# Modulated transformer with two attention kinds, gated linear attention and gated feed-forward

A Trainium2 kernel in raw Bass, and a series of changes to it. Each change is traced through the code, then its result is given.

Python code appends instructions to five queues (PE, activation, DVE, pool and SP); `op` makes each instruction add 1 to its queue's semaphore and returns that count as a token, and `wait` turns a token into `wait_ge`. Weight slabs are loaded into three `raw` slots; the `mod` slabs are multiplied from `raw` into `M`, and the others are split into high and low parts in `wh` and `wl` and multiplied into the PSUM slots `S`. The attention loop pipelines items of one head and one query block: `qk` forms scores, `ex` the exponentials, `tr` transposes them, `av` multiplies by the values, and `join` with `take_out` adds the two parts and moves the result to `oa` or `ob`, while modulation sums fill spare slots. Later phases place new tensors over old ones at fixed offsets from `U`, so each first write must wait for the old tensor's last reader. The last feed-forward product leaves `xt`, which is normalised with `rs3` and `V_FIN` and sent to `out`.

## The inputs

The reference program's inputs, by name, type and shape:

~~~text
x: float32 [1, 1024, 1024]
c: float32 [1, 1024]
ctx: float32 [1, 256, 1024]
c_ctx: float32 [1024]
w_mod: float32 [1, 1024, 6144]
b_mod: float32 [1, 6144]
norm1_g: float32 [1, 1024]
w_in: float32 [1, 1024, 2304]
qn_a: float32 [1, 64]
kn_a: float32 [1, 64]
sink_a: float32 [1, 8]
qn_b: float32 [1, 64]
kn_b: float32 [1, 64]
rpb_b: float32 [1, 8, 15, 31]
on_a: float32 [1, 512]
on_b: float32 [1, 512]
w_out: float32 [1, 1024, 1024]
norm2_g: float32 [1, 1024]
w_gate: float32 [1, 1024, 2816]
w_up: float32 [1, 1024, 2816]
w_down: float32 [1, 2816, 1024]
mix_norm_w_2: float32 [1, 1024]
ffn_norm_w_2: float32 [1, 1024]
final_norm_w_2: float32 [1024]
gla_w_in_2: float32 [1, 1024, 3088]
gla_w_gate2_2: float32 [1, 16, 512]
gla_b_gate_2: float32 [1, 512]
gla_norm_w_2: float32 [1, 1024]
gla_w_out_2: float32 [1, 1024, 1024]
pool_w_2: float32 [0, 4, 256, 256]
pool_b_2: float32 [0, 4, 256]
pool_scale_2: float32 [0, 1024]
ssd_w_in_2: float32 [0, 1024, 5152]
ssd_conv_w_2: float32 [0, 4, 3072]
ssd_conv_b_2: float32 [0, 3072]
ssd_dt_bias_2: float32 [0, 32]
ssd_a_log_2: float32 [0, 32]
ssd_d_2: float32 [0, 32]
ssd_norm_w_2: float32 [0, 2048]
ssd_w_out_2: float32 [0, 2048, 1024]
sb_w_qkv_2: float32 [0, 1024, 3072]
sb_w_out_2: float32 [0, 1024, 1024]
ffn_w_up_2: float32 [1, 1024, 5632]
ffn_conv_w_2: float32 [1, 3, 5632]
ffn_conv_b_2: float32 [1, 5632]
ffn_w_down_2: float32 [1, 2816, 1024]
~~~

## The kernel

This version passes the check below. Parts that the changes do not touch are left out, as marked.

~~~python
from contextlib import ExitStack
import numpy as np
import concourse.bass as bass
from concourse import mybir
F = mybir.dt.float32
R = mybir.dt.float32r
BF = mybir.dt.bfloat16
ALU = mybir.AluOpType
ACT = mybir.ActivationFunctionType
AX = mybir.AxisListType.X
KB = 1024
BIG = 1.0e30
C_ID, C_ONE, C_BLK, C_PERM, C_SUF, C_DV, C_ML, C_MR = [128 * i for i in range(8)]
C_IND = 1024
C_EPS = 1026
C_N = 1032
V_BMOD, V_N1, V_QA, V_KA, V_QB, V_KB, V_ONA, V_ONB = 0, 48, 56, 57, 58, 59, 60, 64
V_N2, V_MIX, V_FFN, V_FIN, V_GLN, V_CW, V_CB = 68, 76, 84, 92, 100, 108, 240
V_N = 288
M_MOD, M_CMOD, M_G1, M_GC, M_QA, M_QB, M_G2, M_RAW = 0, 48, 64, 72, 80, 81, 82, 96
M_N = 144
DNG = [5, 5, 4, 4, 4]
NPM = 6
NH = 22
# ... lines 25 to 28 left out
    def ffn(gu, dn):
        out, h = [], 0
        order = ffn_order()
        for kind, a in order:
            if kind == "gu":
                out += [(gu + "g", a), (gu + "u", a)]
            else:
                out += [(dn, a * 8 + m) for m in range(8)]
        return out
# ... lines 38 to 43 left out
def ffn_order():
    order, done, start = [], 0, 0
    for g, n in enumerate(DNG):
        while done < min(start + n + 1, NH):
            order.append(("gu", done))
            done += 1
        order.append(("dn", g))
        start += n
    return order
def ln_table():
    return lambda e: e.preload_act_table_set("natural_log")
def activation(*a, **k):
    return lambda e: e.activation(*a, **k)
def matmul(*a, **k):
    return lambda e: e.matmul(*a, **k)
def memset(*a, **k):
    return lambda e: e.memset(*a, **k)
def reciprocal(*a, **k):
    return lambda e: e.reciprocal(*a, **k)
def scalar_tensor_tensor(*a, **k):
    return lambda e: e.scalar_tensor_tensor(*a, **k)
def tensor_copy(*a, **k):
    return lambda e: e.tensor_copy(*a, **k)
def tensor_reduce(*a, **k):
    return lambda e: e.tensor_reduce(*a, **k)
def tensor_scalar(*a, **k):
    return lambda e: e.tensor_scalar(*a, **k)
def tensor_tensor(*a, **k):
    return lambda e: e.tensor_tensor(*a, **k)
def tensor_tensor_reduce(*a, **k):
    return lambda e: e.tensor_tensor_reduce(*a, **k)
def transpose(*a, **k):
    return lambda e: e.transpose(*a, **k)
def build(nc, T, out):
    B0 = 16512
    names = {}
    def at(name, off, shape, dt):
        return nc.alloc_sbuf_tensor_at(name, shape, dt, offset=off)
# ... lines 82 to 98 left out
    A_RAW, A_W = o, o + 12 * KB
# ... lines 100 to 102 left out
    AH = o
    hh = at("hh", o, [128, 8, 1024], R); o += 32 * KB
    hl = at("hl", o, [128, 8, 1024], R); o += 32 * KB
    U = o
    with ExitStack() as ctx:
        sem = lambda n: ctx.enter_context(nc.semaphore(n))
        S = [ctx.enter_context(nc.psum_tensor(f"S{i}", [128, 1024], F)) for i in range(3)]
        M = [ctx.enter_context(nc.psum_tensor(f"M{i}", [128, 512], F)) for i in range(2)]
        class Queue:
            def __init__(self, name):
                self.name, self.sem, self.n, self.items, self.seen = name, sem("s_" + name), 0, [], {}
            def wait(self, *toks):
                for s, v in toks:
                    if self.seen.get(s.name, 0) < v:
                        self.seen[s.name] = v
                        self.items.append(lambda e, s=s, v=v: e.wait_ge(s, v))
            def run(self, f, *toks):
                self.wait(*toks)
                self.items.append(f)
            def op(self, f, *toks):
                self.wait(*toks)
                self.n += 1
                self.items.append(lambda e: f(e).then_inc(self.sem, 1))
                return (self.sem, self.n)
        pe, act, dve, pool, sp = (Queue(n) for n in ("pe", "act", "dve", "pool", "sp"))
        def load(s, n, dst, src, *toks):
            sp.run(lambda e: e.dma_start(dst, src).then_inc(s, 16), *toks)
            return (s, 16 * n)
        class Ring:
            def __init__(self, n):
                self.n, self.i, self.readers, self.held = n, 0, [()] * n, None
            def take(self):
                if self.i % self.n == self.held:
                    self.i += 1
                k = self.i % self.n
                self.i += 1
                return k, self.readers[k]
        slots = Ring(3)
        mslot = Ring(2)
        plan = slab_plan()
        s_raw = [sem(f"s_raw{i}") for i in range(3)]
        raw_free, w_free = {}, {}
        loaded, split = {}, {}
        cur = {"load": 0, "split": 0, "w": 0}
        raw_gate, w_gate = [], []
        def src_of(kind, m):
            if kind == "mod":
                return T["w_mod0"][m], 1024
            if kind in ("d1", "d2"):
                g = m // 8
                k0, k = sum(DNG[:g]), DNG[g]
                return T["w_" + kind][m % 8][:, 128 * k0:128 * (k0 + k)], 128 * k
            return T["w_" + kind][m], 1024
        def load_slab():
            i = cur["load"]
            if i >= (len(plan) if raw_gate else NPM + 18):
                return
            cur["load"] += 1
            src, n = src_of(*plan[i])
            j = i % 3
            loaded[i] = load(s_raw[j], i // 3 + 1, raw[:, j, 0:n], src, *(raw_free[i - 3] if i >= 3 else ()), *raw_gate)
        def split_slab():
            i = cur["split"]
            if i >= len(plan):
                return
            cur["split"] += 1
            if plan[i][0] == "mod":
                return
            n, j, k = src_of(*plan[i])[1], i % 3, cur["w"] % 2
            free = w_free.get(cur["w"] - 2, ()) + tuple(w_gate)
            cur["w"] += 1
            h = wh[:, k, :, :].rearrange("p a b -> p (a b)")[:, 0:n]
            l = wl[:, k, :, :].rearrange("p a b -> p (a b)")[:, 0:n]
            r = raw[:, j, 0:n]
            a = act.op(activation(h, r, ACT.Copy), loaded[i], *free)
            b = pool.op(tensor_tensor(l, r, h.bitcast(F), ALU.subtract), a, loaded[i], *free)
            raw_free[i] = (a, b)
            split[i] = (k, cur["w"] - 1, (a, b))
            load_slab()
        at_slab = {"i": 0, "done": 0, "hold": NPM + 18}
        def split_ahead():
            while cur["split"] < min(at_slab["done"] + 2, at_slab["hold"]):
                split_slab()
        def next_slab(kind):
            i = at_slab["i"]
            at_slab["i"] += 1
            assert plan[i][0] == kind, (plan[i], kind)
            return split[i]
        def slab_done(w_i, tok):
            w_free[w_i] = (tok,)
            at_slab["done"] += 1
            split_ahead()
        class Product:
            def __init__(self, kind, kt, mm, hi, lo, toks, ctx_act=None):
                self.k_, self.w_i, wt = next_slab(kind)
                self.kt, self.mm, self.hi, self.lo, self.toks, self.cx = kt, mm, hi, lo, toks, ctx_act
                self.j, free = slots.take()
                pe.wait(*wt, *free)
                if ctx_act is not None:
                    self.jc, cfree = mslot.take()
                    pe.wait(*cfree)
            def step(self, k, count=False):
# ... lines 205 to 220 left out
                return (pe.sem, pe.n)
        def gemm(kind, kt, mm, hi, lo, toks, fill=(), done=None, ctx_act=None):
            p = Product(kind, kt, mm, hi, lo, toks, ctx_act)
            fill = list(fill)
# ... lines 225 to 232 left out
            return (p.j, p.tok) if ctx_act is None else (p.j, p.jc, p.tok)
        def gemm_pair(kinds, mms, hi, lo, toks, ctx_act=None, fill=()):
            a = Product(kinds[0], 8, mms[0], hi, lo, toks, ctx_act)
            b = Product(kinds[1], 8, mms[1], hi, lo, toks, ctx_act)
            fill = list(fill)
            for k in range(8):
                a.step(k)
                if k < 4:
                    b.step(k)
                if fill:
                    fill.pop(0)()
            for k in range(4, 8):
                b.step(k)
            if ctx_act is not None:
                return (a.j, a.jc, a.tok), (b.j, b.jc, b.tok)
            return (a.j, a.tok), (b.j, b.tok)
        def all_of(toks):
            return tuple(x for t in toks for x in t)
# ... lines 251 to 254 left out
        ID = cst[:, C_ID:C_ID + 128]
        EPS = cst[:, C_EPS:C_EPS + 1]
        hch = at("hch", U, [128, 8, 256], R)
        hcl = at("hcl", U + 8 * KB, [128, 8, 256], R)
        P_QB, P_KA, P_KB, P_V = U, U + 16 * KB, U + 21 * KB, U + 41 * KB
        P_QA, P_CS = U + 66 * KB, U + 82 * KB
        P_SQ, P_RS, P_RP, P_VT = U + 90 * KB, U + 95 * KB, U + 100 * KB, U + 100 * KB
# ... lines 262 to 279 left out
        def mt_load(n):
            t_mt[n] = load(s_mt[n % 4], n // 4 + 1, mtl[:, n % 4, :], T["w_modT"][n], *mt_done.get(n - 4, ()))
# ... lines 282 to 299 left out
        def mt_sum(n):
            for i in range(2):
                c = (M_RAW, M_CMOD)[i] + NPM + n
                t = dve.op(tensor_tensor_reduce(mjk[:, :], mtl[:, n % 4, :], crow[:, i, :], 1.0, 0.0,
                           ALU.mult, ALU.add, mv[:, c:c + 1]), t_mt[n], t_crs, (dve.sem, dve.n))
            mt_done[n] = (t,)
# ... lines 306 to 331 left out
        for m in range(NPM):
            while cur["split"] <= m:
                split_slab()
            for k in range(8):
                f = (matmul(
                    M[jm][:, 2 * m:2 * m + 2], raw[:, m % 3, 128 * k:128 * k + 128], csl[:, 2 * k:2 * k + 2],
                    start=k == 0, stop=k == 7))
                pe.wait(loaded[m])
                if k == 7:
                    t = pe.op(f)
# ... lines 342 to 348 left out
        def xr(k, eng):
            t_xr[k] = eng.op(tensor_tensor(xw[:, k, :], xw[:, k, :], rs[:, :], ALU.mult), t_rs, t_xw[k])
# ... lines 351 to 499 left out
        pt = at("pt", AH + 11 * KB, [128, 2, 2, 7, 128], R)
        qs = at("qs", AH + 25 * KB, [128, 2, 1024], R)
        qx = at("qx", AH + 33 * KB, [128, 1024], R)
        kh = at("kh", AH + 41 * KB, [128, 2, 1280], R)
        kl = at("kl", AH + 51 * KB, [128, 2, 1280], R)
        osq = at("osq", AH + 37 * KB, [128, 512], F)
# ... lines 506 to 508 left out
        bt = at("bt", A_RAW, [128, 2, 1472], F)
        cb = at("cb", A_W, [128, 1024], F)
        mr = at("mr", A_W + 4 * KB, [128, 3, 1024], F)
        oa = at("oa", P_CS, [128, 8, 512], F)
        ob = at("ob", P_QA, [128, 8, 512], F)
        p1 = (st[nu - 1], *st["rs_free"], *free_sq[0], *free_vt[0], *free_rp[0])
        t_cb = load(sem("s_cb"), 1, cb[:, :], T["c_row"].to_broadcast([128, 1024]), *p1)
        t_sk = load(sem("s_sk"), 1, snk[:, 0:8], T["sink"].to_broadcast([128, 8]))
        t_cbs = act.op(activation(cb[:, :], cb[:, :], ACT.Silu), t_cb)
        t_snk = act.op(activation(snk[:, 8:16], snk[:, 0:8], ACT.Copy, scale=-1.0), t_sk)
        s_mr = [sem(f"s_mr{i}") for i in range(3)]
        mr_free, t_mods = {}, []
        def mod_load(n):
            if n < 32:
                st["mr", n] = load(s_mr[n % 3], n // 3 + 1, mr[:, n % 3, :], T["w_modT"][16 - NPM + n], *p1,
                                   *mr_free.get(n - 3, ()))
        def mod_col(n):
            r = mr[:, n % 3, :]
            t = pool.op(tensor_tensor(r, r, cb[:, :], ALU.mult), st["mr", n], t_cbs)
            return t
        def mod_half(n, half):
            r, c = slice(512 * half, 512 * half + 512), mv[:, M_RAW + 16 + n:M_RAW + 17 + n]
            t = dve.op(tensor_tensor_reduce(mr[:, n % 3, r], mr[:, n % 3, r], cb[:, r], 1.0, c if half else 0.0,
                       ALU.mult, ALU.add, c), st["mr", n], t_cbs, *st.get("mh", ()))
            st["mh"] = (t,)
            if half:
                mr_free[n] = (t,)
                t_mods.append(t)
                mod_load(n + 3)
        def mod_sum(n, t):
            r = mr[:, n % 3, :]
            t = act.op(activation(r, r, ACT.Copy, accum_out=mv[:, M_RAW + 16 + n:M_RAW + 17 + n]), t)
            mr_free[n] = (t,)
            t_mods.append(t)
            mod_load(n + 3)
        s_bt = [sem("s_bt0"), sem("s_bt1")]
        bt_free, t_bt = {}, {}
        def bias_table(h):
            t_bt[h] = load(s_bt[h % 2], h // 2 + 1, bt[:, h % 2, :], T["bias"][h], *p1, *bt_free.get(h - 2, ()))
        def bias_neg(h):
            t_bt[h] = act.op(activation(bt[:, h % 2, :], bt[:, h % 2, :], ACT.Copy, scale=-1.0), t_bt[h])
        heads = []
        for p in range(4):
# ... lines 552 to 558 left out
        for n, (kind, h, p) in enumerate(heads):
            for b in range(8):
                if kind == "a":
                    b0, b1 = max(b - 1, 0), min(b + 1, 7)
                    items.append((n, kind, h, p, b, 128 * b0, 128 * (b1 - b0 + 1)))
                else:
                    items.append((n, kind, h, p, b, start[b], size[b]))
        srd, ptr, pring, ptring = Ring(2), Ring(2), Ring(3), Ring(2)
        srd.readers = [slots.readers[0], slots.readers[1]]
        banks = [S[2][:, 0:512], S[2][:, 512:1024]]
        ptr.readers = [slots.readers[2], slots.readers[2]]
        oring, otr = Ring(2), Ring(2)
        oring.readers = [mslot.readers[0], mslot.readers[1]]
        it = {}
        q_rd, v_rd, t_qk, t_vh = {}, {}, {}, {}
        s_hd = [sem("s_hd0"), sem("s_hd1")]
        n_hd = [0, 0]
        def halves(n):
            return slice(64 * (n % 2), 64 * (n % 2) + 64), slice(64 - 64 * (n % 2), 128 - 64 * (n % 2))
        def prep_head(n):
            kind, h, p = heads[n]
            z = n % 2
            own, other = halves(n)
            src, u = (qa[:, p, :], 10 + p) if p < 4 else (qb[:, p - 4, :], 10 + p)
            free = q_rd.get(z, ())
            first = n < 2
            lo = dve if first else pool
            def hi(dst, src):
                if first:
                    return act.op(activation(dst, src, ACT.Copy), *t_ready[u], *p1, *free)
                return pool.op(tensor_copy(dst, src), *t_ready[u], *p1, *free, (pool.sem, pool.n))
            ta = hi(qs[own, z, :], src[own, :])
            tb = lo.op(tensor_tensor(qx[own, :], src[own, :], qs[own, z, :].bitcast(F), ALU.subtract),
                       ta, *t_ready[u], *p1, *free, (pool.sem, pool.n))
            n_hd[z] += 1
            t = load(s_hd[z], n_hd[z], qs[other, z, :].bitcast(F), qx[own, :].bitcast(F), tb)
            if n < 2 or kind == "b":
                k, u = (ka[:, :], 0) if kind == "a" else (kb[:, p - 4, :], p - 3)
                ta = hi(kh[own, z, :], k[own, :])
                tb = lo.op(tensor_tensor(kl[own, z, :], k[own, :], kh[own, z, :].bitcast(F), ALU.subtract),
                           ta, *t_ready[u], *p1, *free, (pool.sem, pool.n))
                load(s_hd[z], n_hd[z] + 1, kh[other, z, :].bitcast(F), kh[own, z, :].bitcast(F), ta)
                n_hd[z] += 2
                t = load(s_hd[z], n_hd[z], kl[other, z, :].bitcast(F), kl[own, z, :].bitcast(F), tb)
            t_qk[n] = (t, tb)
            if not first:
                pool.wait(tb)
        def keep_warm(n):
            bk, free = ptr.take()
            pe.wait(t_msk, *free)
            for _ in range(n):
                t = pe.op(matmul(banks[bk], idb[:, :], mlb[:, :].unsqueeze(1).to_broadcast([128, 4, 128]), start=True, stop=True))
            ptr.readers[bk] = (t,)
        def prep_v(n):
            z = n % 2
            c = 64 * n if n < 2 else 128 + 64 * (n - 8)
            u = 5 if n < 2 else 6 + (n - 8) // 2
            free = v_rd.get(z, ())
            v = vv[:, :, c:c + 64]
            h_, l_ = vh[:, z, :, 0:64], vh[:, z, :, 64:128]
            if n < 2:
                ta = act.op(activation(h_, v, ACT.Copy), *t_ready[u], *p1, *free)
            else:
                ta = pool.op(tensor_copy(h_, v), *t_ready[u], *p1, *free)
            tb = pool.op(tensor_tensor(l_, v, h_.bitcast(F), ALU.subtract), ta, *t_ready[u], *p1, *free)
            t_vh[z, n >= 8] = (ta, tb)
        def qk(i):
            n, kind, h, p, b, k0, L = items[i]
            s_, free = srd.take()
            D = S[s_]
            z = n % 2
            Q = qs[:, z, 128 * b:128 * b + 128]
            pe.wait(*free)
            if i >= 4:
                join(i - 4, s_)
            pe.wait(*t_qk[n], t_msk)
            w = 256 + L
            parts = [(0, 256, 1024, None)]
            n1 = min(256, L)
            if kind == "a":
                m = (256, mlb) if b > 0 else (384, mrb)
                parts.append((256, 256 + n1, k0, m))
                if L > 256:
                    parts.append((512, w, k0 + 256, (512, mrb)))
            else:
                parts += [(256, 512, k0, None), (512, w, k0 + 256, None)]
            for c0, c1, kc, m in parts:
                for x, K in enumerate((kh, kl)):
                    f = matmul(D[:, c0:c1], Q, K[:, z, kc:kc + c1 - c0], start=x == 0, stop=x == 1 and m is None)
                    if c1 == w and x == 1 and m is None:
                        t = pe.op(f)
                    else:
                        pe.run(f)
                if m is not None:
                    f = matmul(D[:, m[0]:m[0] + 128], idb[:, :], m[1][:, :], start=False, stop=True)
                    if c1 == w:
                        t = pe.op(f)
                    else:
                        pe.run(f)
            q_rd[z] = (t,)
            col = b + 8 * (n % 4)
            nm = nmx[:, col:col + 1]
            old = it.get(("col", col), ())
            it[i, "j"] = (take_out(i - 4, s_, t),) if i >= 4 else ()
            if kind == "a":
                t = dve.op(tensor_reduce(nm, D[:, 0:w], AX, ALU.min), t, *old)
                t = dve.op(tensor_scalar(nm, nm, snk[:, 8 + h:9 + h], None, ALU.min), t, t_snk)
            else:
                bc = bcol[b]
                t = dve.op(tensor_reduce(nm, D[:, 0:256], AX, ALU.min), t, *old)
                t = dve.op(tensor_tensor_reduce(D[:, 256:w], D[:, 256:w], bt[:, h % 2, bc:bc + L], 1.0, nm,
                           ALU.add, ALU.min, nm), t, t_bt[h])
                bt_free[h] = (t,)
            it[i] = (s_, w, t, col, old)
        def ex(i):
            s_, w, t, col, old = it[i]
            D, nm = S[s_], nmx[:, col:col + 1]
            pk, pfree = pring.take()
            t = act.op(activation(pp[:, pk, 0:w], D[:, 0:w], ACT.Exp, bias=nm, scale=-1.0,
                       accum_out=den[:, col:col + 1]), t, *pfree, *old)
            srd.readers[s_] = (t, *it[i, "j"])
            it[i] = (pk, t)
        def tr(i):
            n, kind, h, p, b, k0, L = items[i]
            pk, t = it[i]
            pe.wait(t)
            nt = (256 + L + 127) // 128
            tk, tfree = ptring.take()
            toks = []
            for half in range(2):
                tiles = list(range(4 * half, min(4 * half + 4, nt)))
                if not tiles:
                    continue
                bk, free = ptr.take()
                pe.wait(*free)
                for x in tiles:
                    f = transpose(banks[bk][:, 128 * (x - 4 * half):128 * (x - 4 * half) + 128],
                                  pp[:, pk, 128 * x:128 * x + 128], ID)
                    if x == tiles[-1]:
                        tp = pe.op(f)
                    else:
                        pe.run(f)
                pring.readers[pk] = (tp,)
                src = banks[bk][:, 0:128 * len(tiles)]
                H, Lo = (pt[:, tk, y, 4 * half:4 * half + len(tiles), :].rearrange("p a b -> p (a b)") for y in (0, 1))
                ta = act.op(activation(H, src, ACT.Copy), tp, *tfree)
                tb = dve.op(tensor_tensor(Lo, src, H.bitcast(F), ALU.subtract), tp, ta, *tfree)
                toks += [ta, tb]
                ptr.readers[bk] = (ta, tb)
            it[i, "t"] = (tk, toks, nt)
        def av(i):
            n, kind, h, p, b, k0, L = items[i]
            tk, toks, nt = it[i, "t"]
            ok, free = oring.take()
            pe.wait(*toks, *free, *t_vh[n % 2, kind == "b"])
            tiles = [8, 9] + [k0 // 128 + x for x in range(nt - 2)]
            for x, v in enumerate(tiles):
                f = matmul(M[ok][:, 0:256], vh[:, n % 2, v, :], pt[:, tk, :, x, :], start=x == 0, stop=x == nt - 1)
                if x == nt - 1:
                    t = pe.op(f)
                else:
                    pe.run(f)
            ptring.readers[tk] = (t,)
            v_rd[n % 2] = (t,)
            o_, ofree = otr.take()
            t = act.op(activation(ot[:, o_, :], M[ok][:, 0:256], ACT.Copy), t, *ofree, *p1)
            oring.readers[ok] = (t,)
            it[i, "o"] = (o_, t)
        def join(i, s_):
            o_, t = it[i, "o"]
            pe.wait(t, t_ii)
            pe.run(matmul(S[s_][:, 960:1024], ot[:, o_, 0:128], ii[:, :], start=True, stop=False))
            t = pe.op(matmul(S[s_][:, 960:1024], ot[:, o_, 128:256], ii[:, :], start=False, stop=True))
            otr.readers[o_] = (t,)
            return t
        def take_out(i, s_, t):
            n, kind, h, p, b, k0, L = items[i]
            buf = oa if kind == "a" else ob
            t = dve.op(tensor_copy(buf[:, b, 64 * h:64 * h + 64], S[s_][:, 960:1024]), t, *p1)
            if b % 4 == 3:
                c = 8 * (n % 4) + b - 3
                dst, dc, te = buf[:, b - 3:b + 1, 64 * h:64 * h + 64], den[:, c:c + 4], it[i][1]
                if kind == "a":
                    te = act.op(activation(dsn[:, c:c + 4], nmx[:, c:c + 4], ACT.Exp, bias=snk[:, h:h + 1]), te, t_sk)
                    te = dve.op(tensor_tensor(dc, dc, dsn[:, c:c + 4], ALU.add), te)
                r = dve.op(reciprocal(rdn[:, c:c + 4], dc), te, *it.get(("rdn", c), ()))
                R4 = rdn[:, c:c + 4].unsqueeze(2).to_broadcast([128, 4, 64])
                to = pool.op(tensor_tensor(dst, dst, R4, ALU.mult), t, r)
                it["rdn", c] = (to,)
                for x in range(4):
                    it["col", c + x] = (r,)
                it[kind, "o"] = to
            return t
        def out_square(n, b):
            c = 8 * n + b
            st["osq"] = act.op(activation(osq[:, :], (oa, ob)[n][:, b, :], ACT.Square, accum_out=oss[:, c:c + 1]),
                               it["ab"[n], "o"], *st.get("osq_t", ()), *p1)
            st["osq_t"] = (st["osq"],)
        def out_scale(n, b, eng):
            buf, c = (oa, ob)[n][:, b, :], 8 * n + b
            t_on[n, b] = eng.op(tensor_scalar(buf, buf, ors[:, c:c + 1], None, ALU.mult), st["or", n])
        def out_ln(n):
            o8 = slice(8 * n, 8 * n + 8)
            st["ln", n] = act.op(activation(ors[:, o8], oss[:, o8], ACT.Ln, bias=EPS, scale=1.0 / 512), st["osq"])
        def out_exp(n):
            o8 = slice(8 * n, 8 * n + 8)
            st["or", n] = act.op(activation(ors[:, o8], ors[:, o8], ACT.Exp, scale=-0.5), st["ln", n])
        t_on = {}
        t_ii = dve.op(tensor_tensor(ii[:, :], cst[:, C_ID:C_ID + 64], cst[:, C_ID + 64:C_ID + 128], ALU.add), *p1)
        t_pz = dve.op(memset(pp[:, :, 832:896], 0.0), *p1)
        pe.wait(t_pz)
        bias_table(0)
        bias_table(1)
        for n in range(3):
            mod_load(n)
        prep_head(0)
        prep_head(1)
        prep_v(0)
        prep_v(1)
        NI = len(items)
        keep_warm(60)
        for i in range(NI + 4):
            if i < NI:
                n, kind, h, p, b = items[i][:5]
                if kind == "b" and b == 0:
                    bias_neg(h)
                qk(i)
                if b == 7 and kind == "b" and h + 2 < 8:
                    bias_table(h + 2)
                if b == 1 and 1 <= n < 15:
                    prep_head(n + 1)
                if b == 2 and 7 <= n < 15:
                    prep_v(n + 1)
            if i >= NI:
                z, free = srd.take()
                pe.wait(*free)
                srd.readers[z] = (take_out(i - 4, z, join(i - 4, z)),)
            if 1 <= i < 4:
                keep_warm(8)
            if 1 <= i <= NI:
                tr(i - 1)
            if i < NI:
                ex(i)
            if 2 <= i < NI + 2:
                av(i - 2)
            if i >= 56 and i % 2 and i < 128:
                mod_half(i // 4, i // 2 % 2)
            elif i % 4 == 1 and i < 56:
                t_mc = mod_col(i // 4)
            elif i % 4 == 3 and i < 56:
                mod_sum(i // 4, t_mc)
            if 68 <= i < 76:
                out_square(0, i - 68)
            if i == 76:
                out_ln(0)
                out_exp(0)
            if i % 4 == 3 and 79 <= i < 111:
                out_scale(0, (i - 79) // 4, pool)
            if i == NI - 1:
                raw_gate.extend(bt_free[6] + bt_free[7])
                for _ in range(3):
                    load_slab()
            if i == NI:
                for b in range(4):
                    out_square(1, b)
        for b in range(4, 8):
            out_square(1, b)
        out_ln(1)
        w_gate.extend([t_mods[-1], t_cbs])
        at_slab["hold"] = len(plan)
        split_ahead()
        t = dve.op(tensor_tensor(mv[:, M_MOD + 16:M_MOD + 48], mv[:, M_RAW + 16:M_RAW + 48],
                   vec[:, V_BMOD + 16:V_BMOD + 48], ALU.add), t_mods[-1])
        t_mod = dve.op(scalar_tensor_tensor(mv[:, M_G2:M_G2 + 8], mv[:, M_MOD + 32:M_MOD + 40], 1.0,
                       vec[:, V_N2:V_N2 + 8], ALU.add, ALU.mult), t)
        xt = at("xt", U, [128, 8, 1024], F)
        x2 = at("x2", U + 32 * KB, [128, 1024], F)
        sqt = at("sqt", U + 36 * KB, [128, 2, 1024], F)
        rs2 = at("rs2", U + 44 * KB, [128, 1024], F)
        tt_ = at("tt_", U + 48 * KB, [128, 3, 1024], F)
        s_xt = [sem(f"s_xt{i}") for i in range(8)]
        att_done = (it["b", "o"], (pe.sem, pe.n))
        t_xt = [(load(s_xt[k], 1, xt[:, k, :], T["xT"][k][:, 0:1024], *att_done),) for k in range(8)]
        slots.readers = [srd.readers[0], srd.readers[1], ptr.readers[0] + ptr.readers[1]]
        mslot.readers = [oring.readers[0], oring.readers[1]]
        t_h = [()] * 8
        def turn(k):
            n, f_ = k // 4, k % 4
            buf, g = (oa, ob)[n], vec[:, V_ONA + k:V_ONA + k + 1]
            for half in range(2):
                j, free = mslot.take()
                pe.wait(*free)
                for b in range(4):
                    pe.wait(t_on[n, 4 * half + b])
                    f = transpose(M[j][:, 128 * b:128 * b + 128], buf[:, 4 * half + b, 128 * f_:128 * f_ + 128], ID)
                    if b == 3:
# ... lines 855 to 871 left out
        def square(k, tok, X):
            a, free = sqr.take()
            if k == 6:
                act.run(ln_table())
            t = act.op(activation(sqt[:, a, :], X[:, k, :], ACT.Square), *tok, *free, *x2s.get("ovl", ()))
            if k == 0:
                t = pool.op(tensor_copy(x2[:, :], sqt[:, a, :]), t, *x2s["free"])
            elif k < 7:
                t = pool.op(tensor_tensor(x2[:, :], x2[:, :], sqt[:, a, :], ALU.add), t, *x2s["tok"])
            else:
                x2s["last"] = (a, t)
            sqr.readers[a] = (t,)
            if k < 7:
                x2s["tok"] = (t,)
        def rstd(dst, free_dst=()):
            j, free = slots.take()
            one = cst[:, C_ONE:C_ONE + 128]
            a, t7 = x2s["last"]
            pe.wait(*free, *x2s["tok"])
            for c in (0, 512):
                pe.run(matmul(S[j][:, c:c + 512], one, x2[:, c:c + 512], start=True, stop=False))
            t = [pe.op(matmul(S[j][:, c:c + 512], one, sqt[:, a, c:c + 512], start=False, stop=True), t7)
                 for c in (0, 512)]
            x2s["free"] = sqr.readers[a] = (t[1],)
            for i, c in enumerate((0, 512)):
                t[i] = act.op(activation(dst[:, c:c + 512], S[j][:, c:c + 512], ACT.Ln, bias=EPS), t[i], *free_dst)
            slots.readers[j] = (t[1],)
            return act.op(activation(dst[:, :], dst[:, :], ACT.Exp, scale=-0.5), t[1])
        ttr = Ring(3)
        def normed(G, SH, toks):
            t_rs = rstd(rs2)
            out_, ys = [], {}
            def first(k):
                a, free = ttr.take()
                y = tt_[:, a, :]
                t = dve.op(scalar_tensor_tensor(y, xt[:, k, :], G[:, k:k + 1], rs2[:, :], ALU.mult, ALU.mult),
                           t_rs, *toks[k], *free)
                s = None if SH is None else SH[:, k:k + 1]
                if s is not None and k % 2:
                    t = act.op(activation(y, y, ACT.Identity, bias=s), t)
                if s is None or k % 2:
                    ta = act.op(activation(hh[:, k, :], y, ACT.Copy), t)
                else:
                    ta = act.op(activation(hh[:, k, :], y, ACT.Identity, bias=s), t)
                ys[k] = (a, y, s, ta)
            first(0)
            for k in range(8):
                if k < 7:
                    first(k + 1)
                a, y, s, ta = ys[k]
                h = hh[:, k, :].bitcast(F)
                if s is None or k % 2:
                    tb = (pool if k % 2 else dve).op(tensor_tensor(hl[:, k, :], y, h, ALU.subtract), ta)
                else:
                    tb = dve.op(scalar_tensor_tensor(hl[:, k, :], y, s, h, ALU.add, ALU.subtract), ta)
                ttr.readers[a] = (tb,)
                out_.append((ta, tb))
            return out_
        fin = None
        def residual(k, j, t, gate, sq_last):
            f = (scalar_tensor_tensor(xt[:, k, :], S[j][:, :], gate, xt[:, k, :], ALU.mult, ALU.add)) \
                if gate is not None else (tensor_tensor(xt[:, k, :], S[j][:, :], xt[:, k, :], ALU.add))
            t = dve.op(f, t, t_mod, *t_xt[k])
            slots.readers[j] = (t,)
            t_xt[k] = (t,)
            if sq_last:
                square(k, (t,), xt)
                if fin is not None and k < 7:
                    t_xt[k] = (act.op(activation(xt[:, k, :], xt[:, k, :], ACT.Copy,
                                                 scale=vec[:, V_FIN + k:V_FIN + k + 1]), (act.sem, act.n), t),)
        x2s["ovl"] = att_done
        x2s["free"] = att_done
        pair = gemm_pair(("out", "out"), (128, 128), hh, hl, t_h,
                         fill=[lambda k=k: turn(k) for k in range(3, 8)] + [lambda: None] * 3)
        for m in range(8):
            j, t = pair[m] if m < 2 else gemm("out", 8, 128, hh, hl, t_h)
            residual(m, j, t, mv[:, M_MOD + 16 + m:M_MOD + 17 + m], True)
        fh = at("fh", U + 60 * KB, [128, 6, 1024], R)
        fl = at("fl", U + 84 * KB, [128, 6, 1024], R)
        sg = at("sg", U + 44 * KB, [128, 2, 1024], F)
        pr = at("pr", U + 52 * KB, [128, 2, 1024], F)
        hid_free = {}
        hid = {}
        def emit_hidden(j_, y, ty, r, ring_k):
            q = j_ % 6
            ta = dve.op(tensor_copy(fh[:, q, :], y), ty, *hid_free.get(j_ - 6, ()))
            tb = pool.op(tensor_tensor(fl[:, q, :], y, fh[:, q, :].bitcast(F), ALU.subtract), ty, ta)
            hid[j_] = (ta, tb)
            return tb
        def down(kind, g, gate, final):
            k0, n = sum(DNG[:g]), DNG[g]
            for m in range(8):
                k_, w_i, wt = next_slab(kind)
                j, free = slots.take()
                pe.wait(*wt, *free)
                for k in range(n):
                    q = (k0 + k) % 6
                    pe.wait(*hid[k0 + k])
                    for i_, (w, x) in enumerate(((wh, fh), (wh, fl), (wl, fh))):
                        stt, en = k == 0 and i_ == 0, k == n - 1 and i_ == 2
                        for c in (0, 512):
                            f = (matmul(
                                S[j][:, c:c + 512], w[:, k_, k, :], x[:, q, c:c + 512], start=stt, stop=en))
                            if en and c:
                                t = pe.op(f)
                            else:
                                pe.run(f)
                slab_done(w_i, t)
                gt = gate[:, m:m + 1] if gate is not None else None
                residual(m, j, t, gt, final)
            for k in range(n):
                hid_free[k0 + k] = (t,)
# ... lines 984 to 1036 left out
        def decay_a(i):
            t = pe.op(matmul(Z, glr[0:17, 128 * i:128 * i + 128], wg2[0:17, :], start=True, stop=True),
                      t_glr, t_w2, *dec["z"])
            g = ge[:, 0, :]
            ta = act.op(activation(g, Z, ACT.Abs), t, *dec["g"])
            ta = act.op(activation(g, g, ACT.Exp, scale=-1.0), ta)
            ta = act.op(activation(g, g, ACT.Ln, bias=1.0), ta)
            tb = dve.op(scalar_tensor_tensor(gz[:, 0, :], Z, 0.0, g, ALU.min, ALU.subtract), ta, t, *dec["g"])
            dec["z"] = dec["t"] = (tb,)
# ... lines 1046 to 1059 left out
        def decay(i):
            return [None, lambda: decay_a(i), None, None, None, None, lambda: decay_b(i)]
# ... lines 1062 to 1143 left out
        def scan_step(h, c):
            kv(h, c)
            if len(lag) > 2:
                oo()
        def head_squares(h, t):
            for d in range(2):
                ta = act.op(activation(gsq[:, d, :], go_[:, h % 2, d, :], ACT.Square), t, *free_gsq[0])
            st["hs"] = pool.op(tensor_tensor(gsq[:, 0, :], gsq[:, 0, :], gsq[:, 1, :], ALU.add), ta)
        def head_norm(h):
# ... lines 1153 to 1160 left out
            O = vo[:, h, :, :].rearrange("p a b -> p (a b)")
# ... lines 1162 to 1167 left out
        def scan_fill(x):
            if not 0 <= x <= 9:
                return ()
            h, half = x // 2, x % 2
            steps = [lambda c=c: scan_step(h, 8 * half + c) for c in range(8)] if x < 8 else \
                [lambda: (oo() if lag else None)] * 3 + [None] * 5
            if half == 1 and h > 0:
                inner = steps[3]
                steps[3] = lambda: ((inner() if inner else None), head_norm(h - 1))
            return steps
# ... lines 1178 to 1195 left out
        for m in range(8):
# ... lines 1197 to 1200 left out
            t_h.append((ta, tb))
        t_xt = []
        for k in range(8):
            t_xt.append((load(s_xt[k], 2, xt[:, k, :], T["spill"][k], *t_h[k], t_sp),))
        x2s["ovl"] = ((pe.sem, pe.n),)
        x2s["free"] += x2s["ovl"]
        pair = gemm_pair(("go", "go"), (128, 128), hh, hl, t_h)
# ... lines 1208 to 1210 left out
        ttr.readers = [all_of(t_h)] * 3
        t_h = normed(vec[:, V_FFN:V_FFN + 8], None, t_xt)
        ub = at("ub", U + 40 * KB, [128, 2, 1026], F)
        tg_ = at("tg_", U + 49 * KB, [128, 1, 1024], F)
# ... lines 1215 to 1223 left out
        def conv(j, t, buf, which, n):
            a, free = ubr.take()
            x = buf[:, 0, :]
            t0 = act.op(activation(ub[:, a, 2:1026], S[j][:, :], ACT.Copy), t, *free)
            w = [vec[:, V_CW + 44 * i + n:V_CW + 44 * i + n + 1] for i in range(3)]
            t1 = act.op(activation(x, S[j][:, :], ACT.Identity, scale=w[2], bias=vec[:, V_CB + n:V_CB + n + 1]),
                        *tring[which])
            slots.readers[j] = (t1,)
            t2 = dve.op(scalar_tensor_tensor(x, ub[:, a, 1:1025], w[1], x, ALU.mult, ALU.add), t0, t1)
            t3 = dve.op(scalar_tensor_tensor(x, ub[:, a, 0:1024], w[0], x, ALU.mult, ALU.add), t2)
            ubr.readers[a] = (t3,)
            return t3
        fin = []
        for kind, a in ffn_order():
            if kind == "gu":
                if a == 0:
                    (jg, tg), up = gemm_pair(("f2g", "f2u"), (128, 128), hh, hl, t_h)
                else:
                    jg, tg = gemm("f2g", 8, 128, hh, hl, t_h)
                t = conv(jg, tg, tg_, 0, a)
                ts = act.op(activation(tg_[:, 0, :], tg_[:, 0, :], ACT.Silu), t)
                ju, tu = up if a == 0 else gemm("f2u", 8, 128, hh, hl, t_h)
                t = conv(ju, tu, tv_, 1, 22 + a)
                t = dve.op(tensor_tensor(tv_[:, 0, :], tv_[:, 0, :], tg_[:, 0, :], ALU.mult), t, ts)
                tring[0] = (t,)
                tb = emit_hidden(a, tv_[:, 0, :], t, None, None)
                tring[1] = (tb,)
            else:
                down("d2", a, None, a == len(DNG) - 1)
        rs3 = at("rs3", U + 92 * KB, [128, 1024], F)
        t = rstd(rs3)
        s_out = sem("s_out")
        for k in (7, 2, 0, 5, 1, 3, 6, 4):
            x = xt[:, k, :]
            if k == 7:
                ta = dve.op(scalar_tensor_tensor(x, x, vec[:, V_FIN + 7:V_FIN + 8], rs3[:, :], ALU.mult, ALU.mult),
                            t, *t_xt[k])
            else:
                ta = (pool if k in (2, 5, 6) else dve).op(tensor_tensor(x, x, rs3[:, :], ALU.mult), t, *t_xt[k])
            fin.append((k, ta))
        for k, ta in fin:
            t_out = load(s_out, fin.index((k, ta)) + 1, out[k], xt[:, k, :], ta)
        sp.wait(t_out)
        assert at_slab["i"] == len(plan), (at_slab, len(plan))
        block = ctx.enter_context(nc.Block())
        @block.tensor
        def _(e):
            for f in pe.items:
                f(e)
        @block.scalar
        def _(e):
            for f in act.items:
                f(e)
        @block.vector
        def _(e):
            for f in dve.items:
                f(e)
        @block.gpsimd
        def _(e):
            for f in pool.items:
                f(e)
        @block.sync
        def _(e):
            for f in sp.items:
                f(e)
# ... lines 1289 to 1330 left out
def cols(v):
    return np.ascontiguousarray(v).reshape(-1, 128).T
def slabs(w):
    k, m = w.shape
    return np.ascontiguousarray(w.reshape(k // 128, 128, m // 128, 128).transpose(2, 1, 0, 3)).reshape(m // 128, 128, k)
def layout(i):
    f = np.float32
    A = {}
# ... lines 1339 to 1388 left out
def kernel(**inputs):
# ... lines 1390 to 1393 left out
    T = {}
    for name, a in arrays.items():
        T[name] = nc.dram_tensor(f"in_{name}", a.shape, mybir.dt.from_np(a.dtype), kind="ExternalInput").ap()
    T["spill"] = nc.dram_tensor("spill", (8, 128, 1024), F).ap()
    out = nc.dram_tensor("out_0", (8, 128, 1024), F, kind="ExternalOutput").ap()
# ... lines 1399 to 1403 left out
~~~

## The check

Each version is built for the chip and then run in the instruction-level simulator with its race detector on. The run must end, and the outputs must be finite and agree with the reference within bounds. A version can fail by a data race (a PSUM bank conflict among them), a semaphore race, a deadlock, NaN or inf, wrong values, a read of memory that it has not written, or a refusal by the build. The simulator fills memory that was never written with NaN and refuses most reads of bytes that still belong to an earlier tile.

## Change 1, to the kernel above

~~~diff
--- before.py
+++ after.py
@@ -526,15 +526,6 @@
             r = mr[:, n % 3, :]
             t = pool.op(tensor_tensor(r, r, cb[:, :], ALU.mult), st["mr", n], t_cbs)
             return t
-        def mod_half(n, half):
-            r, c = slice(512 * half, 512 * half + 512), mv[:, M_RAW + 16 + n:M_RAW + 17 + n]
-            t = dve.op(tensor_tensor_reduce(mr[:, n % 3, r], mr[:, n % 3, r], cb[:, r], 1.0, c if half else 0.0,
-                       ALU.mult, ALU.add, c), st["mr", n], t_cbs, *st.get("mh", ()))
-            st["mh"] = (t,)
-            if half:
-                mr_free[n] = (t,)
-                t_mods.append(t)
-                mod_load(n + 3)
         def mod_sum(n, t):
             r = mr[:, n % 3, :]
             t = act.op(activation(r, r, ACT.Copy, accum_out=mv[:, M_RAW + 16 + n:M_RAW + 17 + n]), t)
@@ -582,19 +573,15 @@
             src, u = (qa[:, p, :], 10 + p) if p < 4 else (qb[:, p - 4, :], 10 + p)
             free = q_rd.get(z, ())
             first = n < 2
+            ta = act.op(activation(qs[own, z, :], src[own, :], ACT.Copy), *t_ready[u], *p1, *free)
             lo = dve if first else pool
-            def hi(dst, src):
-                if first:
-                    return act.op(activation(dst, src, ACT.Copy), *t_ready[u], *p1, *free)
-                return pool.op(tensor_copy(dst, src), *t_ready[u], *p1, *free, (pool.sem, pool.n))
-            ta = hi(qs[own, z, :], src[own, :])
             tb = lo.op(tensor_tensor(qx[own, :], src[own, :], qs[own, z, :].bitcast(F), ALU.subtract),
                        ta, *t_ready[u], *p1, *free, (pool.sem, pool.n))
             n_hd[z] += 1
             t = load(s_hd[z], n_hd[z], qs[other, z, :].bitcast(F), qx[own, :].bitcast(F), tb)
             if n < 2 or kind == "b":
                 k, u = (ka[:, :], 0) if kind == "a" else (kb[:, p - 4, :], p - 3)
-                ta = hi(kh[own, z, :], k[own, :])
+                ta = act.op(activation(kh[own, z, :], k[own, :], ACT.Copy), *t_ready[u], *p1, *free)
                 tb = lo.op(tensor_tensor(kl[own, z, :], k[own, :], kh[own, z, :].bitcast(F), ALU.subtract),
                            ta, *t_ready[u], *p1, *free, (pool.sem, pool.n))
                 load(s_hd[z], n_hd[z] + 1, kh[other, z, :].bitcast(F), kh[own, z, :].bitcast(F), ta)
@@ -616,10 +603,7 @@
             free = v_rd.get(z, ())
             v = vv[:, :, c:c + 64]
             h_, l_ = vh[:, z, :, 0:64], vh[:, z, :, 64:128]
-            if n < 2:
-                ta = act.op(activation(h_, v, ACT.Copy), *t_ready[u], *p1, *free)
-            else:
-                ta = pool.op(tensor_copy(h_, v), *t_ready[u], *p1, *free)
+            ta = act.op(activation(h_, v, ACT.Copy), *t_ready[u], *p1, *free)
             tb = pool.op(tensor_tensor(l_, v, h_.bitcast(F), ALU.subtract), ta, *t_ready[u], *p1, *free)
             t_vh[z, n >= 8] = (ta, tb)
         def qk(i):
@@ -787,7 +771,7 @@
                     bias_table(h + 2)
                 if b == 1 and 1 <= n < 15:
                     prep_head(n + 1)
-                if b == 2 and 7 <= n < 15:
+                if b == 4 and 7 <= n < 15:
                     prep_v(n + 1)
             if i >= NI:
                 z, free = srd.take()
@@ -801,11 +785,9 @@
                 ex(i)
             if 2 <= i < NI + 2:
                 av(i - 2)
-            if i >= 56 and i % 2 and i < 128:
-                mod_half(i // 4, i // 2 % 2)
-            elif i % 4 == 1 and i < 56:
+            if i % 4 == 1 and i < 128:
                 t_mc = mod_col(i // 4)
-            elif i % 4 == 3 and i < 56:
+            if i % 4 == 3 and i < 128:
                 mod_sum(i // 4, t_mc)
             if 68 <= i < 76:
                 out_square(0, i - 68)
@@ -1233,7 +1215,6 @@
             t3 = dve.op(scalar_tensor_tensor(x, ub[:, a, 0:1024], w[0], x, ALU.mult, ALU.add), t2)
             ubr.readers[a] = (t3,)
             return t3
-        fin = []
         for kind, a in ffn_order():
             if kind == "gu":
                 if a == 0:
@@ -1250,19 +1231,14 @@
                 tring[1] = (tb,)
             else:
                 down("d2", a, None, a == len(DNG) - 1)
+        fo = at("fo", U + 60 * KB, [128, 8, 1024], F)
         rs3 = at("rs3", U + 92 * KB, [128, 1024], F)
         t = rstd(rs3)
         s_out = sem("s_out")
-        for k in (7, 2, 0, 5, 1, 3, 6, 4):
-            x = xt[:, k, :]
-            if k == 7:
-                ta = dve.op(scalar_tensor_tensor(x, x, vec[:, V_FIN + 7:V_FIN + 8], rs3[:, :], ALU.mult, ALU.mult),
-                            t, *t_xt[k])
-            else:
-                ta = (pool if k in (2, 5, 6) else dve).op(tensor_tensor(x, x, rs3[:, :], ALU.mult), t, *t_xt[k])
-            fin.append((k, ta))
-        for k, ta in fin:
-            t_out = load(s_out, fin.index((k, ta)) + 1, out[k], xt[:, k, :], ta)
+        for k in range(8):
+            ta = dve.op(scalar_tensor_tensor(fo[:, k, :], xt[:, k, :], vec[:, V_FIN + k:V_FIN + k + 1],
+                        rs3[:, :], ALU.mult, ALU.mult), t, *t_xt[k])
+            t_out = load(s_out, k + 1, out[k], fo[:, k, :], ta)
         sp.wait(t_out)
         assert at_slab["i"] == len(plan), (at_slab, len(plan))
         block = ctx.enter_context(nc.Block())
~~~

The change moves the remaining modulation sums to `mod_col` and `mod_sum`, does the high-part copies of `prep_head` and `prep_v` on the activation queue, calls `prep_v` at `b == 4`, and writes outputs through `fo`. Two things are to be checked: whether every reader of `fh` and `fl` has finished before `fo` and `rs3` overwrite them, and whether `vh` is rewritten only after its last `av` reader.

`fo` spans U + 60 KB to U + 92 KB: all six 4 KB slots of `fh` and slots 0 and 1 of `fl`. `rs3` at U + 92 KB is slot 2 of `fl`. Their last readers are the matmuls in `down`; the pool subtraction in `emit_hidden` also reads `fh`, and those matmuls wait for it. The Ln in `rstd(rs3)` waits for a PE count taken by matmuls issued after every `down` matmul, and the Trainium skill (TensorE: Matmul & The Clock Gate) states that matmuls complete in program order. Those reads are therefore over when `rs3` is written, and each `fo` write waits for the Exp that follows.

`prep_v(n + 1)` at `b == 4` rewrites `vh` entry (n + 1) % 2, last used by head n - 1. That head's final item, 8n - 1, passes `av(i - 2)` in iteration 8n + 1, so `v_rd` holds its token three iterations before `free` is read. Head n uses the other entry. The activation copy and the pool subtraction both wait `*free`, and the subtraction also waits `ta`. No reader is overtaken. The activation copies in `prep_head(n + 1)` wait `*free` too, the `q_rd` token of head n - 1's last scores.

Verdict: it passes the check.

Result: the version passed the check.

## Change 2, on top of change 1

~~~diff
--- before.py
+++ after.py
@@ -613,8 +613,7 @@
             z = n % 2
             Q = qs[:, z, 128 * b:128 * b + 128]
             pe.wait(*free)
-            if i >= 4:
-                join(i - 4, s_)
+            tj = join(i - 3, s_) if i >= 3 else None
             pe.wait(*t_qk[n], t_msk)
             w = 256 + L
             parts = [(0, 256, 1024, None)]
@@ -643,7 +642,6 @@
             col = b + 8 * (n % 4)
             nm = nmx[:, col:col + 1]
             old = it.get(("col", col), ())
-            it[i, "j"] = (take_out(i - 4, s_, t),) if i >= 4 else ()
             if kind == "a":
                 t = dve.op(tensor_reduce(nm, D[:, 0:w], AX, ALU.min), t, *old)
                 t = dve.op(tensor_scalar(nm, nm, snk[:, 8 + h:9 + h], None, ALU.min), t, t_snk)
@@ -654,6 +652,7 @@
                            ALU.add, ALU.min, nm), t, t_bt[h])
                 bt_free[h] = (t,)
             it[i] = (s_, w, t, col, old)
+            it[i, "j"] = (take_out(i - 3, s_, tj),) if i >= 3 else ()
         def ex(i):
             s_, w, t, col, old = it[i]
             D, nm = S[s_], nmx[:, col:col + 1]
@@ -761,7 +760,7 @@
         prep_v(1)
         NI = len(items)
         keep_warm(60)
-        for i in range(NI + 4):
+        for i in range(NI + 3):
             if i < NI:
                 n, kind, h, p, b = items[i][:5]
                 if kind == "b" and b == 0:
@@ -776,7 +775,7 @@
             if i >= NI:
                 z, free = srd.take()
                 pe.wait(*free)
-                srd.readers[z] = (take_out(i - 4, z, join(i - 4, z)),)
+                srd.readers[z] = (take_out(i - 3, z, join(i - 3, z)),)
             if 1 <= i < 4:
                 keep_warm(8)
             if 1 <= i <= NI:
@@ -1215,6 +1214,7 @@
             t3 = dve.op(scalar_tensor_tensor(x, ub[:, a, 0:1024], w[0], x, ALU.mult, ALU.add), t2)
             ubr.readers[a] = (t3,)
             return t3
+        fin = []
         for kind, a in ffn_order():
             if kind == "gu":
                 if a == 0:
@@ -1231,14 +1231,19 @@
                 tring[1] = (tb,)
             else:
                 down("d2", a, None, a == len(DNG) - 1)
-        fo = at("fo", U + 60 * KB, [128, 8, 1024], F)
         rs3 = at("rs3", U + 92 * KB, [128, 1024], F)
         t = rstd(rs3)
         s_out = sem("s_out")
-        for k in range(8):
-            ta = dve.op(scalar_tensor_tensor(fo[:, k, :], xt[:, k, :], vec[:, V_FIN + k:V_FIN + k + 1],
-                        rs3[:, :], ALU.mult, ALU.mult), t, *t_xt[k])
-            t_out = load(s_out, k + 1, out[k], fo[:, k, :], ta)
+        for k in (7, 2, 0, 5, 1, 3, 6, 4):
+            x = xt[:, k, :]
+            if k == 7:
+                ta = dve.op(scalar_tensor_tensor(x, x, vec[:, V_FIN + 7:V_FIN + 8], rs3[:, :], ALU.mult, ALU.mult),
+                            t, *t_xt[k])
+            else:
+                ta = (pool if k in (2, 5, 6) else dve).op(tensor_tensor(x, x, rs3[:, :], ALU.mult), t, *t_xt[k])
+            fin.append((k, ta))
+        for k, ta in fin:
+            t_out = load(s_out, fin.index((k, ta)) + 1, out[k], xt[:, k, :], ta)
         sp.wait(t_out)
         assert at_slab["i"] == len(plan), (at_slab, len(plan))
         block = ctx.enter_context(nc.Block())
~~~

The change joins each item three iterations later instead of four, emits `take_out` after the score reductions with `tj` as its token, and scales and outputs `xt` in place. Two things are to be checked: whether `take_out` reads `S[s_]` only when no matmul still writes that bank, and whether every row of `xt` receives `V_FIN` exactly once, after `square` has read it.

`join` writes columns 960 to 1023 of `S[s_]` and the score matmuls write columns 0 to w - 1. The first reduction on DVE waits for `t`, the last score matmul, and `take_out` now stands behind the reductions in that strict FIFO queue. PE has left the bank when the copy reads it. In the output part, rows 0 to 6 are scaled once in `residual`, behind their Square through `(act.sem, act.n)`, and row 7 once in the final product. Both places hold.

The activation queue decides. A slot of `S` is two banks, and columns 512 to 1023 share the second. `ex(i)` reads `D[:, 0:w]` and waits for the token in `it[i]`, which for an item of kind `a` belongs to the `tensor_scalar` one DVE instruction before `take_out`. For item 3, block 3 of head 0, L is 384, w is 640 and `s_` is 1. The Exp reads columns 512 to 639 of `S[1]` while DVE may be reading columns 960 to 1023, and no wait orders them. The Trainium skill (PSUM — Partial Sum Buffer) says that two engines reading one bank and quadrant collide, so a chip can return corrupted data.

Verdict: it fails with a data race.

Result: the version failed with a data race.

~~~text
PsumBankConflict: PSUM bank conflict (core 0): Activation READ(S1) and the earlier DVE READ(S1) both use PSUM bank 3, partitions 0-31, and nothing orders them: the earlier instruction is DVE instruction #142 and engine Activation is only synchronized with DVE instructions through #141. Two engines may not access one 2048-byte PSUM bank within the same 32-partition quadrant at the same time, reads included and whether or not their bytes overlap (here partitions 0-127 on DVE and 0-127 on Activation): the bank is one single-ported RAM per partition and the hardware does not arbitrate. On trn2 the NEFF runs to completion and NRT reports TRAINIUM_NC_ERROR_TYPE_PSUM_COLLISION (NRT_EXEC_COMPLETED_WITH_ERR, code 1004), a colliding read can return corrupted data and a colliding Activation or DVE write is mostly dropped; measured for every pairing of a PE write, an Activation read or write and a DVE read or write in one block, clean across quadrants and across banks. Order the two with a semaphore wait, or put them on different banks. (neuron-cc's scheduler fences such pairs, in a pass concourse does not run; Tile serializes the accesses to each PSUM bank.)
[cut]
~~~

## Change 3, on top of change 1

~~~diff
--- before.py
+++ after.py
@@ -160,7 +160,7 @@
             cur["load"] += 1
             src, n = src_of(*plan[i])
             j = i % 3
-            loaded[i] = load(s_raw[j], i // 3 + 1, raw[:, j, 0:n], src, *(raw_free[i - 3] if i >= 3 else ()), *raw_gate)
+            loaded[i] = load(s_raw[j], i // 3 + 1, raw[:, j, 0:n], src, *(raw_free[i - 3] if i >= 4 else ()), *raw_gate)
         def split_slab():
             i = cur["split"]
             if i >= len(plan):
@@ -1215,6 +1215,7 @@
             t3 = dve.op(scalar_tensor_tensor(x, ub[:, a, 0:1024], w[0], x, ALU.mult, ALU.add), t2)
             ubr.readers[a] = (t3,)
             return t3
+        fin = []
         for kind, a in ffn_order():
             if kind == "gu":
                 if a == 0:
@@ -1231,14 +1232,19 @@
                 tring[1] = (tb,)
             else:
                 down("d2", a, None, a == len(DNG) - 1)
-        fo = at("fo", U + 60 * KB, [128, 8, 1024], F)
         rs3 = at("rs3", U + 92 * KB, [128, 1024], F)
         t = rstd(rs3)
         s_out = sem("s_out")
-        for k in range(8):
-            ta = dve.op(scalar_tensor_tensor(fo[:, k, :], xt[:, k, :], vec[:, V_FIN + k:V_FIN + k + 1],
-                        rs3[:, :], ALU.mult, ALU.mult), t, *t_xt[k])
-            t_out = load(s_out, k + 1, out[k], fo[:, k, :], ta)
+        for k in (7, 2, 0, 5, 1, 3, 6, 4):
+            x = xt[:, k, :]
+            if k == 7:
+                ta = dve.op(scalar_tensor_tensor(x, x, vec[:, V_FIN + 7:V_FIN + 8], rs3[:, :], ALU.mult, ALU.mult),
+                            t, *t_xt[k])
+            else:
+                ta = (pool if k in (2, 5, 6) else dve).op(tensor_tensor(x, x, rs3[:, :], ALU.mult), t, *t_xt[k])
+            fin.append((k, ta))
+        for k, ta in fin:
+            t_out = load(s_out, fin.index((k, ta)) + 1, out[k], xt[:, k, :], ta)
         sp.wait(t_out)
         assert at_slab["i"] == len(plan), (at_slab, len(plan))
         block = ctx.enter_context(nc.Block())
~~~

The change makes `load_slab` apply the `raw_free` tokens from slab 4 instead of slab 3, and scales and outputs `xt` in place instead of through `fo`. Two things are to be checked: whether the load of slab 3 into `raw` is ordered after the matmuls that read slab 0, and whether every row of `xt` receives `V_FIN` exactly once, after `square` has read it.

`raw` has three slots, so slab 3 goes to slot 3 % 3 = 0, the slot of slab 0, and its load raises `s_raw[0]` from 16 to 32. With `if i >= 4` the tokens `raw_free[0]`, which stand for the readers of slab 0, are no longer passed to that load. `*raw_gate` adds nothing: the list starts empty and is extended in the attention loop at `i == NI - 1`. The load of slab 3 therefore carries no wait of its own.

The eight matmuls for m = 0 read `raw[:, m % 3, 128 * k:128 * k + 128]` and, as far as `raw` goes, wait only for `loaded[0]`, which is `s_raw[0]` at 16. That value says slab 0 has arrived; it does not hold off the next write. SP can issue the second load while PE is reading, and PE can then multiply rows of slab 3 as if they were slab 0. This is a race on `raw`, harmful on a chip too.

The output part holds: `residual` scales rows 0 to 6 once after their Square, and the final product applies `V_FIN` to row 7.

Verdict: it fails with a data race.

Result: the version failed with a data race.

~~~text
RaceCondition: Single-core race (core 0)
READ(raw_64) without proper synchronization with prior op WRITE(raw_64) that updates s_raw0 to 32, but this READ only waited on s_raw0 >= 16. The prior op is SDMA packets on HWDGE queue of SP (qSPDynamicHW) engines 0,1,2,3,4,5,6,7,8,9,10,11,12,13,14,15 (#22 on engine 0).
Prior Instruction I-21159 :  SP DMACopy out=[dt.float32@raw_64_set:[[3072, 128], [1, 1024]]] in=[dt.float32@in_w_mod0_set+393216:[[1024, 128], [1, 1024]]] queue=qSPDynamicHW mode=Copy oob_is_err=True cce_op=AluOpType.bypass single_packet=False ant_dge_precooked=True  update:S[s_raw0]+=16
[cut]
~~~

## Change 4, to the kernel above

~~~diff
--- before.py
+++ after.py
@@ -787,7 +787,7 @@
                     bias_table(h + 2)
                 if b == 1 and 1 <= n < 15:
                     prep_head(n + 1)
-                if b == 2 and 7 <= n < 15:
+                if b == 4 and 7 <= n < 15:
                     prep_v(n + 1)
             if i >= NI:
                 z, free = srd.take()
@@ -801,11 +801,11 @@
                 ex(i)
             if 2 <= i < NI + 2:
                 av(i - 2)
-            if i >= 56 and i % 2 and i < 128:
+            if i >= 64 and i % 2 and i < 128:
                 mod_half(i // 4, i // 2 % 2)
-            elif i % 4 == 1 and i < 56:
+            elif i % 4 == 1 and i < 64:
                 t_mc = mod_col(i // 4)
-            elif i % 4 == 3 and i < 56:
+            elif i % 4 == 3 and i < 64:
                 mod_sum(i // 4, t_mc)
             if 68 <= i < 76:
                 out_square(0, i - 68)
~~~

The change calls `prep_v` at `b == 4` instead of `b == 2`, and moves the switch from `mod_col` and `mod_sum` to `mod_half` from iteration 56 to 64. Two things are to be checked: whether `t_vh` and `vh` for a head are set before its first `av` and after their last reader, and whether each `mr` slot is loaded, summed once and released across the switch.

`prep_v(n + 1)` runs in iteration 8n + 4. The first `av` of head n + 1 is for item 8n + 8 and is emitted in iteration 8n + 10, so the tokens in `t_vh` exist and `pe.wait` includes them. The entry (n + 1) % 2 was last read for head n - 1; its final item 8n - 1 passes `av` in iteration 8n + 1, before `t_vh` is replaced, and leaves its token in `v_rd`. For n = 7 this is item 55 in iteration 57, against `prep_v(8)` in iteration 60. Both pool instructions wait `*free`, and the subtraction also waits `ta`. Values are set in time and never overwritten early.

Below i = 64 the residues 1 and 3 give `mod_col` and `mod_sum` for n = 0 to 15. Odd i from 65 to 127 give `mod_half` for n = 16 to 31, half 0 and then half 1. Loads 3 to 18 follow `mod_sum` 0 to 15, loads 19 to 31 follow second halves, and each waits `mr_free[n - 3]` for its slot. Each column is summed once.

Verdict: it passes the check.

Result: the version passed the check.

## Change 5, on top of change 1

~~~diff
--- before.py
+++ after.py
@@ -613,8 +613,8 @@
             z = n % 2
             Q = qs[:, z, 128 * b:128 * b + 128]
             pe.wait(*free)
-            if i >= 4:
-                join(i - 4, s_)
+            if i >= 3:
+                join(i - 3, s_)
             pe.wait(*t_qk[n], t_msk)
             w = 256 + L
             parts = [(0, 256, 1024, None)]
@@ -643,7 +643,7 @@
             col = b + 8 * (n % 4)
             nm = nmx[:, col:col + 1]
             old = it.get(("col", col), ())
-            it[i, "j"] = (take_out(i - 4, s_, t),) if i >= 4 else ()
+            it[i, "j"] = (take_out(i - 3, s_, t),) if i >= 3 else ()
             if kind == "a":
                 t = dve.op(tensor_reduce(nm, D[:, 0:w], AX, ALU.min), t, *old)
                 t = dve.op(tensor_scalar(nm, nm, snk[:, 8 + h:9 + h], None, ALU.min), t, t_snk)
@@ -761,7 +761,7 @@
         prep_v(1)
         NI = len(items)
         keep_warm(60)
-        for i in range(NI + 4):
+        for i in range(NI + 3):
             if i < NI:
                 n, kind, h, p, b = items[i][:5]
                 if kind == "b" and b == 0:
@@ -776,7 +776,7 @@
             if i >= NI:
                 z, free = srd.take()
                 pe.wait(*free)
-                srd.readers[z] = (take_out(i - 4, z, join(i - 4, z)),)
+                srd.readers[z] = (take_out(i - 3, z, join(i - 3, z)),)
             if 1 <= i < 4:
                 keep_warm(8)
             if 1 <= i <= NI:
~~~

The change joins and takes out each attention item three iterations after its scores instead of four, and shortens the loop's tail by one iteration. Two things are to be checked: whether `it[i - 3, "o"]` and its `ot` copy are available when `join` runs without a circular wait between queues, and whether the tail still joins every last item before `out_square` and `out_scale` read `ob`.

`av(i - 2)` in iteration i - 1 handles item i - 3 and stores `it[i - 3, "o"]`, so `join(i - 3, s_)` in iteration i finds its token and waits for the activation copy into `ot`. `otr` has two slots: `av` of item j, in iteration j + 2, reuses the slot of item j - 2, which was joined in iteration j + 1, so `ofree` already names that reader. A token exists only once its instruction has been appended, so every wait points backwards in one common emission order and no circle can close.

`qk` joins items 0 to NI - 4; the tail iterations NI, NI + 1 and NI + 2 join NI - 3, NI - 2 and NI - 1, and the last `av` is in iteration NI + 1. At `i == NI`, `out_square(1, b)` reads rows 0 to 3, completed by item NI - 5 in iteration NI - 2. Rows 4 to 7 are read after the loop, behind the pool product of item NI - 1 in `it["b", "o"]`. `out_scale` waits `st["or", n]`, which follows those squares through `out_ln` and `out_exp`.

Verdict: it passes the check.

Result: the version passed the check.

## Change 6, on top of change 5

~~~diff
--- before.py
+++ after.py
@@ -1215,6 +1215,7 @@
             t3 = dve.op(scalar_tensor_tensor(x, ub[:, a, 0:1024], w[0], x, ALU.mult, ALU.add), t2)
             ubr.readers[a] = (t3,)
             return t3
+        fin = []
         for kind, a in ffn_order():
             if kind == "gu":
                 if a == 0:
@@ -1231,14 +1232,19 @@
                 tring[1] = (tb,)
             else:
                 down("d2", a, None, a == len(DNG) - 1)
-        fo = at("fo", U + 60 * KB, [128, 8, 1024], F)
         rs3 = at("rs3", U + 92 * KB, [128, 1024], F)
         t = rstd(rs3)
         s_out = sem("s_out")
-        for k in range(8):
-            ta = dve.op(scalar_tensor_tensor(fo[:, k, :], xt[:, k, :], vec[:, V_FIN + k:V_FIN + k + 1],
-                        rs3[:, :], ALU.mult, ALU.mult), t, *t_xt[k])
-            t_out = load(s_out, k + 1, out[k], fo[:, k, :], ta)
+        for k in (7, 2, 0, 5, 1, 3, 6, 4):
+            x = xt[:, k, :]
+            if k == 7:
+                ta = dve.op(scalar_tensor_tensor(x, x, vec[:, V_FIN + 7:V_FIN + 8], rs3[:, :], ALU.mult, ALU.mult),
+                            t, *t_xt[k])
+            else:
+                ta = (pool if k in (2, 5, 6) else dve).op(tensor_tensor(x, x, rs3[:, :], ALU.mult), t, *t_xt[k])
+            fin.append((k, ta))
+        for k, ta in fin:
+            t_out = load(s_out, fin.index((k, ta)) + 1, out[k], xt[:, k, :], ta)
         sp.wait(t_out)
         assert at_slab["i"] == len(plan), (at_slab, len(plan))
         block = ctx.enter_context(nc.Block())
~~~

The change sets `fin` to a list before the last feed-forward loop, so `residual` scales `xt` by `V_FIN`, and replaces `fo` with in-place products on two engines followed by the output loads. Two things are to be checked: whether each row's scaling follows the `square` read and precedes the product with `rs3`, and whether every row of `xt` receives `V_FIN` exactly once.

In the last `down`, `residual` writes row k of `xt` on DVE and passes that token to `square`, whose activation reads the row into `sqt`; the pool sums read `sqt` and `x2`, not `xt`. `square` adds one counted activation instruction, so `(act.sem, act.n)` names exactly that Square, and the in-place Copy with `scale=vec[:, V_FIN + k:V_FIN + k + 1]` waits for it. `t_xt[k]` becomes the Copy's token, and the final `tensor_tensor` with `rs3` waits for it on pool or DVE. The order is read, scale, multiply.

`fin = None` stands until `fin = []`, which precedes the last `ffn_order()` loop, so earlier calls of `residual` leave rows unscaled. In that loop `sq_last` is true only for a = 4, which occurs once and visits each row once. Rows 0 to 6 meet `k < 7`; row 7 skips the Copy and takes `V_FIN + 7` in the final `scalar_tensor_tensor`, which waits for the Exp queued after its Square. Each of the eight loads then waits for its own `ta`, and SP waits for 16 * 8 = 128 on `s_out`.

Verdict: it passes the check.

Result: the version passed the check.

## Change 7, on top of change 5

~~~diff
--- before.py
+++ after.py
@@ -613,8 +613,7 @@
             z = n % 2
             Q = qs[:, z, 128 * b:128 * b + 128]
             pe.wait(*free)
-            if i >= 3:
-                join(i - 3, s_)
+            tj = join(i - 3, s_) if i >= 3 else None
             pe.wait(*t_qk[n], t_msk)
             w = 256 + L
             parts = [(0, 256, 1024, None)]
@@ -1215,6 +1214,7 @@
             t3 = dve.op(scalar_tensor_tensor(x, ub[:, a, 0:1024], w[0], x, ALU.mult, ALU.add), t2)
             ubr.readers[a] = (t3,)
             return t3
+        fin = []
         for kind, a in ffn_order():
             if kind == "gu":
                 if a == 0:
@@ -1231,14 +1231,19 @@
                 tring[1] = (tb,)
             else:
                 down("d2", a, None, a == len(DNG) - 1)
-        fo = at("fo", U + 60 * KB, [128, 8, 1024], F)
         rs3 = at("rs3", U + 92 * KB, [128, 1024], F)
         t = rstd(rs3)
         s_out = sem("s_out")
-        for k in range(8):
-            ta = dve.op(scalar_tensor_tensor(fo[:, k, :], xt[:, k, :], vec[:, V_FIN + k:V_FIN + k + 1],
-                        rs3[:, :], ALU.mult, ALU.mult), t, *t_xt[k])
-            t_out = load(s_out, k + 1, out[k], fo[:, k, :], ta)
+        for k in (7, 2, 0, 5, 1, 3, 6, 4):
+            x = xt[:, k, :]
+            if k == 7:
+                ta = dve.op(scalar_tensor_tensor(x, x, vec[:, V_FIN + 7:V_FIN + 8], rs3[:, :], ALU.mult, ALU.mult),
+                            t, *t_xt[k])
+            else:
+                ta = (pool if k in (2, 5, 6) else dve).op(tensor_tensor(x, x, rs3[:, :], ALU.mult), t, *t_xt[k])
+            fin.append((k, ta))
+        for k, ta in fin:
+            t_out = load(s_out, fin.index((k, ta)) + 1, out[k], xt[:, k, :], ta)
         sp.wait(t_out)
         assert at_slab["i"] == len(plan), (at_slab, len(plan))
         block = ctx.enter_context(nc.Block())
~~~

The change stores the token of `join` in `tj`, leaving `take_out` on `t`, and replaces the outputs through `fo` with `V_FIN` scaling in `residual` and in-place products on `xt`. Two things are to be checked: whether each row's scaling is ordered between the `square` read and the product with `rs3`, and whether the `t` passed to `take_out` covers the `join` writes to `S[s_]`.

With `fin` a list, `residual` in the final `down` calls `square(k, (t,), xt)` and then queues the scaling Copy. At that moment `act.n` is the count of the Square just added, so the Copy waits until row k has been read. Its token replaces `t_xt[k]`, for which the product with `rs3` waits on DVE or pool. Row 7 skips the Copy; its `V_FIN + 7` enters in the final instruction, behind the Exp that follows its Square. Rows 0 to 6 are scaled between the two steps and row 7 in the second, each once.

`join(i - 3, s_)` puts two matmuls into columns 960 to 1023 of `S[s_]`, the second counted, and PE issues them before the score matmuls of item i. `t` is the count of the last score matmul. The Trainium skill (TensorE: Matmul & The Clock Gate) has matmuls complete in program order, so reaching `t` means that both `join` matmuls and every score write in that bank are done. `take_out` waits for `t` and stands before the reductions on DVE, whose final token `ex` waits for. `tj` is stored and used by nothing.

Verdict: it passes the check.

Result: the version passed the check.
